# A change to a kernel

A Trainium2 kernel in Tile. Each change is traced through the code before it is run; then its result is given, and at the end why.

## The inputs

From the reference program:

~~~python
D_MODEL = 1024
BATCH = 1
SEQ = 256
DEPTH = 2
CTX_LEN = 256
GRID_W = 64
BRANCH_W = 256
N_BRANCH = 4
CONF_K = 31
SCONV_K = 3
DIFF_HEADS = 4
DIFF_DK = 32
DIFF_DV = 2 * DIFF_DK
RET_HEADS = 4
RET_DK = 32
RET_DV = 2 * RET_DK
RET_CHUNK = 128
Q_BLOCK = 128
ROPE_BASE = 10000.0
N_EXPERTS = 16
N_GROUPS = 4
EXPERTS_PER_GROUP = N_EXPERTS // N_GROUPS
TOP_K = 2
D_FF_EXPERT = 512
MOE_BLOCK = 256
EPS = 1e-6
IN_SPLITS = (2 * BRANCH_W,
             3 * BRANCH_W,
             DIFF_HEADS * 2 * DIFF_DK,
             DIFF_HEADS * 2 * DIFF_DK,
             DIFF_HEADS * DIFF_DV,
             RET_HEADS * RET_DK,
             RET_HEADS * RET_DK,
             RET_HEADS * RET_DV,
             BRANCH_W)
IN_COLS = sum(IN_SPLITS)
kernel_name = 'hybrid_gated_branch_dit_moe'
~~~

The reference program's inputs, by name, type and shape:

~~~text
x: float32 [1, 256, 1024]
c: float32 [1, 1024]
ctx: float32 [1, 256, 1024]
c_ctx: float32 [1024]
w_mod: float32 [2, 1024, 6144]
b_mod: float32 [2, 6144]
g_norm1: float32 [2, 1024]
g_norm2: float32 [2, 1024]
w_in: float32 [2, 1024, 2816]
conv_a_w: float32 [2, 31, 256]
conv_a_b: float32 [2, 256]
conv_a_g: float32 [2, 256]
conv_a_beta: float32 [2, 256]
conv_b_w: float32 [2, 3, 256]
lam_q1: float32 [2, 32]
lam_k1: float32 [2, 32]
lam_q2: float32 [2, 32]
lam_k2: float32 [2, 32]
diff_g: float32 [2, 64]
ret_ld_f: float32 [2, 4]
ret_ld_b: float32 [2, 4]
w_gate: float32 [2, 1024, 4096]
b_gate: float32 [2, 4096]
w_branch: float32 [2, 4, 256, 1024]
w_o: float32 [2, 1024, 1024]
w_router: float32 [1024, 16]
b_router: float32 [16]
w1_e: float32 [2, 16, 1024, 512]
w3_e: float32 [2, 16, 1024, 512]
w2_e: float32 [2, 16, 512, 1024]
g_final: float32 [1024]
~~~

## The kernel

This version passes the check below. Parts that the changes do not touch are left out, as marked.

~~~python
import math
from contextlib import ExitStack, contextmanager
import numpy as np
import concourse.bass as bass
import concourse.tile as tile
from concourse import mybir
from concourse._compat import with_exitstack
F32 = mybir.dt.float32
F32R = mybir.dt.float32r
I32 = mybir.dt.int32
AF = mybir.ActivationFunctionType
OP = mybir.AluOpType
AX = mybir.AxisListType.X
D = 1024
KT = D // 128
SEQ = 256
NTOK = 512
DEPTH = 2
NEXP = 16
EPS = 1e-6
CONV_K = 31
PAD = CONV_K // 2
BRANCHES = (1, 0, 2, 3)
ZCOLS = (256, 0, 384, 128, 1280, 1408, 1536, 1664, None, 2048, 2176, 2560, 2688, 768, 1024, 512, 896, 1152, 640)
SWAP = [(i + 16) % 32 for i in range(32)]
ZS = ((2, 2), (2, 1))
VS = ((2, 2), (2, 2))
GS = ((2, 4), (2, 2))
PAR = {}
# ... lines 30 to 35 left out
NPAR = _n
CST = {}
_n = 0
for _name, _w in (("ident", 128), ("bo64", 128), ("ubef", 128), ("bo2", 2), ("hm", 4), ("rk16", 16), ("rk4", 4),
                  ("erow", 16), ("elow", 256), ("rrow", 14), ("cap0", 14), ("st0", 14), ("cap1", 14), ("st1", 14),
                  ("scap", 2), ("sst", 2), ("sel", 32), ("blk", 16), ("obase", 16), ("cos", 256), ("sin", 256),
                  ("bmask", 256)):
    CST[_name] = (_n, _w)
    _n += _w
NCST = _n
NCST2 = 2 * 512 + 4 * 256
NSTAT = 2
NDYN = NEXP - NSTAT
SCAP = (128,) * NSTAT
DCAP = ((160, 160, 128, 128, 128, 128, 128, 64, 64, 64, 32, 32, 32, 32),
        (128, 128, 64, 64, 64, 64) + (32,) * 8)
SSTART = tuple(128 * i for i in range(NSTAT))
DSTART = tuple(tuple(sum(SCAP) + sum(c[:r]) for r in range(NDYN)) for c in DCAP)
NSLOT = tuple(sum(SCAP) + sum(c) for c in DCAP)
NOVF = (9, 8)
NRAW = (12, 14)
ORDER0 = ("s0", "s1", 13, 0, 12, 1, 11, 2, 10, 3, 9, 4, 8, 5, 7, 6)
ORDER = (ORDER0, ("s0", "s1", 13, 0, 12, 1, 11, 2, 10, 3, 9, 4, 8, 5, 7, 6))
LEAD = (14, 14)
XBUFS = ({128: 3, 64: 3, 32: 6}, {128: 2, 64: 4, 32: 8})
def steps_of(l):
    out, prev = [], None
    for x in ORDER[l]:
        out += [(x, k) for k in range(8)]
        if prev is not None:
            out += [(prev, k) for k in range(8, 12)]
        prev = x
    return out + [(prev, k) for k in range(8, 12)]
BATCH = ((("s0", 0, 128), ("s1", 0, 128)),
# ... lines 70 to 78 left out
def slot_of(l, x):
    return SSTART[int(x[1:])] if isinstance(x, str) else DSTART[l][x]
def cap_of(l, x):
    return SCAP[int(x[1:])] if isinstance(x, str) else DCAP[l][x]
@with_exitstack
def trunk_kernel(ctx: ExitStack, tc: tile.TileContext, x_d, c_d, wmod_d, win_d, wgb_d, wo_d, wexp_d, par_d, cst_d,
                 cst2_d, out_d):
    nc = tc.nc
    V, S, G, PE = nc.vector, nc.scalar, nc.gpsimd, nc.tensor
    per = ctx.enter_context(tc.tile_pool(name="per", bufs=1))
    dram = ctx.enter_context(tc.tile_pool(name="dram", bufs=1, space=bass.MemoryType.DRAM))
    psa = ctx.enter_context(tc.tile_pool(name="psa", bufs=2, space=bass.MemoryType.PSUM))
    extra = {"pool": None, "mm": 0, "aux": 0}
    def ptile(tag):
        extra[tag] += 1
        p = extra["pool"] if extra["pool"] is not None and extra[tag] % 2 else psa
        return p.tile([128, 512], F32, name=tag, tag=tag, bufs=2)
    def pmm():
        return ptile("mm")
    def paux():
        return ptile("aux")
    @contextmanager
    def more_psum(name):
        with tc.tile_pool(name=name, bufs=2, space=bass.MemoryType.PSUM, reuse_waits="tile") as p:
            extra["pool"] = p
            try:
                yield
            finally:
                extra["pool"] = None
    cT = per.tile([128, 8, 2], F32, name="cT")
    nc.sync.dma_start(cT, c_d.rearrange("p (k c) -> p k c", c=2))
    cst = per.tile([128, NCST], F32, name="cst")
    nc.sync.dma_start(cst, cst_d)
    par = []
    for l in range(DEPTH):
        t = per.tile([128, NPAR], F32, name=f"par{l}")
        nc.sync.dma_start(t, par_d[l])
        par.append(t)
    big = ctx.enter_context(tc.tile_pool(name="big", bufs=1))
    xs = dram.tile([128, KT, SEQ], F32, name="xs")
    X = {}
    def load_x(l, chunk):
        X[0] = big.tile([128, KT, NTOK], F32, name="xT", tag="big")
        T = NTOK if l == 0 else SEQ
        src = x_d.rearrange("p (k t) -> p k t", k=KT) if l == 0 else xs
        for k in range(0, KT, chunk):
            nc.sync.dma_start(X[0][:, k:k + chunk, :T], src[:, k:k + chunk])
    load_x(0, 2)
    def C(name):
        o, w = CST[name]
        return cst[:, o:o + w]
    def Pm(l, name):
        o, w = PAR[name]
        return par[l][:, o:o + w]
    ident = C("ident")
    ones = per.tile([128, 128], F32, name="ones")
    V.memset(ones, 1.0)
    neghalf = per.tile([128, 16], F32, name="neghalf")
    V.memset(neghalf, -0.5)
    cs = per.tile([128, 8, 32], F32, name="cs")
    V.memset(cs, 0.0)
    cexp = per.tile([128, 8, 2], F32, name="cexp")
    S.activation(cexp, cT, AF.Exp, scale=-1.0)
    V.tensor_scalar(cexp, cexp, 1.0, None, op0=OP.add)
    V.reciprocal(cexp, cexp)
    V.tensor_mul(cs[:, :, 0:2], cT, cexp)
    modr = [per.tile([128, 48, 2], F32, name=f"mod{l}") for l in range(DEPTH)]
    aff = [per.tile([128, 2, 8, 2], F32, name=f"aff{l}") for l in range(DEPTH)]
    ybuf = dram.tile([NSLOT[0] + 128 * NOVF[0], D], F32, name="ybuf")
    def split(src, hi, lo, scale=None):
        if scale is None:
            S.activation(hi, src, AF.Copy)
            V.tensor_sub(lo, src, hi.bitcast(F32))
        else:
            S.activation(hi, src, AF.Copy, scale=scale)
            V.scalar_tensor_tensor(lo, src, scale, hi.bitcast(F32), op0=OP.mult, op1=OP.subtract)
    def rstd(ps, n, denom, pool):
        v = pool.tile([128, 16], F32, name="rsv", tag="rsv", bufs=2)
        V.tensor_scalar(v[:, :n], ps, 1.0 / denom, EPS, op0=OP.mult, op1=OP.add)
        r = pool.tile([128, 16], F32, name="rsr", tag="rsr", bufs=2)
        G.tensor_tensor(r[:, :n], v[:, :n], neghalf[:, :n], op=OP.pow)
        return r
    def col_rstd(ssq, c0, T, denom, pool):
        n = T // 128
        st = paux()
        for tt in range(n):
            PE.matmul(st[:, tt:tt + 1], lhsT=ssq[:, c0 + tt * 128:c0 + (tt + 1) * 128], rhs=ones[:, 0:1], start=True,
                      stop=True)
        return rstd(st[:, :n], n, denom, pool)
    def row_bcast(r, n):
        bc = paux()
        for tt in range(n):
            PE.matmul(bc[:, tt * 128:(tt + 1) * 128], lhsT=r[:, tt:tt + 1].to_broadcast([128, 128]), rhs=ident,
                      start=True, stop=True)
        return bc
    def token_rstd(ssq, T, denom, pool, c0=0):
        return row_bcast(col_rstd(ssq, c0, T, denom, pool), T // 128)
    def add_sq(ssq, k, c0, T, pool):
        if k == 0:
            S.activation(ssq[:, c0:c0 + T], X[0][:, 0, c0:c0 + T], AF.Square)
        else:
            sq = pool.tile([128, NTOK], F32, name="k2", tag="k2", bufs=7)
            S.activation(sq[:, :T], X[0][:, k, c0:c0 + T], AF.Square)
            V.tensor_add(ssq[:, c0:c0 + T], ssq[:, c0:c0 + T], sq[:, :T])
    def mod_chunk(l, j, raw):
# ... lines 184 to 190 left out
        part = modw[0].tile([128, 512], F32, name="modp", tag="modp", bufs=1)
# ... lines 192 to 199 left out
        if j in (3, 9):
            which = j // 6
            V.scalar_tensor_tensor(aff[l][:, which], modr[l][:, 24 * which + 8:24 * which + 16, :], 1.0,
                                   Pm(l, "g1" if which == 0 else "g2")[:, :, None].to_broadcast([128, 8, 2]),
                                   op0=OP.add, op1=OP.mult)
    per_l = {}
    def expert_raw(l):
        return per_l[l]["raw"].tile([128, 1024], F32, name="eraw", tag="eraw", bufs=NRAW[l])
    def prefetch(l):
        per_l[l]["pre"] = []
        for x, k in steps_of(l)[:NRAW[l]]:
            if not isinstance(x, str):
                break
            r = expert_raw(l)
            nc.sync.dma_start(r, wexp_d[l, int(x[1:]), k])
            per_l[l]["pre"].append(r)
    modw = [None]
    def mixers(l, es_r):
        last = l == DEPTH - 1
        T = SEQ if last else NTOK
        NS = T // SEQ
        lam_init = 0.8 - 0.6 * math.exp(-0.3 * l)
        with ExitStack() as es:
            sp = es.enter_context(tc.tile_pool(name=f"strm{l}", bufs=1, reuse_waits="tile"))
            hp = es.enter_context(tc.tile_pool(name=f"h{l}", bufs=1, reuse_waits="tile"))
            wk = es.enter_context(tc.tile_pool(name=f"wk{l}", bufs=1, reuse_waits="tile"))
            modw[0] = sp
            att_es = ExitStack()
            att = att_es.enter_context(tc.tile_pool(name=f"att{l}", bufs=1, side="right", reuse_waits="tile"))
            def k8(dt=F32, shape=(128, 2048)):
                return att.tile(list(shape), dt, name="k8", tag="k8", bufs=2)
            def k4(shape=(128, 1024)):
                return att.tile(list(shape), F32, name="k4", tag="k4", bufs=4)
            def k2(shape=(128, 512)):
                return wk.tile(list(shape), F32, name="k2", tag="k2", bufs=7)
            def sm(shape):
                return att.tile(list(shape), F32, name="sm", tag="sm", bufs=8)
            def raw():
                return sp.tile([128, 512], F32, name="mraw", tag="mraw", bufs=3)
# ... lines 239 to 241 left out
            def wprep():
                if wseq:
                    src, n = wseq.pop(0)
                    r = sp.tile([128, 1280], F32, name="raw", tag="raw", bufs=4)
                    nc.sync.dma_start(r[:, :n], src)
                    hi = sp.tile([128, 1280], F32R, name="whi", tag="whi", bufs=3)
                    lo = sp.tile([128, 1280], F32R, name="wlo", tag="wlo", bufs=3)
                    split(r[:, :n], hi[:, :n], lo[:, :n])
                    ready.append((hi, lo))
            def wchunk():
                while wseq and len(ready) < 3:
                    wprep()
                return ready.pop(0)
# ... lines 255 to 257 left out
            hH = [hp.tile([128, NTOK], F32R, name="hH", tag="hH", bufs=8) for _ in range(KT)]
            hL = [hp.tile([128, NTOK], F32R, name="hL", tag="hL", bufs=8) for _ in range(KT)]
            A1, sh1 = aff[l][:, 0], modr[l][:, 0:8]
            ssq = k2()
            for c0, n in (((0, NTOK),) if l == 0 else ((0, SEQ), (SEQ, SEQ))):
                for k in range(KT):
                    add_sq(ssq, k, c0, n, wk)
                bc = token_rstd(ssq, n, D, wk, c0)
                for k in range(KT):
                    t = k2()
                    V.tensor_mul(t[:, :n], X[0][:, k, c0:c0 + n], bc[:, :n])
                    hf = k2()
                    for s in range(n // SEQ):
                        sl = slice(s * SEQ, (s + 1) * SEQ)
                        st_ = c0 // SEQ + s
                        S.activation(hf[:, sl], t[:, sl], AF.Identity, scale=A1[:, k, st_:st_ + 1],
                                     bias=sh1[:, k, st_:st_ + 1])
                    split(hf[:, :n], hH[k][:, c0:c0 + n], hL[k][:, c0:c0 + n])
            def mm3(ps, w, xh, xl, kts, n, T_):
                hi, lo = w
                N = len(kts)
                for i, (ws, xs) in enumerate(kts):
                    PE.matmul(ps[:, :T_], lhsT=hi[:, ws], rhs=xh(xs), start=(i == 0), stop=False)
                    PE.matmul(ps[:, :T_], lhsT=hi[:, ws], rhs=xl(xs), start=False, stop=False)
                    PE.matmul(ps[:, :T_], lhsT=lo[:, ws], rhs=xh(xs), start=False, stop=(i == N - 1))
            side = ([], [])
            credit = [0, 0]
            def run_side(*n):
                for i, q in enumerate(side):
                    credit[i] += n[i % len(n)]
                    while credit[i] >= 1:
                        credit[i] -= 1
                        while q and next(q[0], 1):
                            q.pop(0)
            def zchunk(T_, n_side=ZS[l]):
                w = wchunk()
                ps = pmm()
                mm3(ps, w, lambda k: hH[k][:, :T_], lambda k: hL[k][:, :T_],
                    [(slice(k * 128, (k + 1) * 128), k) for k in range(KT)], KT, T_)
                run_side(*n_side)
                return ps
            def ys():
                return (hp.tile([128, 2, T], F32R, name="yH", tag="yH", bufs=2),
                        hp.tile([128, 2, T], F32R, name="yL", tag="yL", bufs=2))
            Y = {}
            if l == 0:
                def mods():
                    for ll, js in ((0, range(4, 12)), (1, range(12))):
                        for j in js:
                            mod_chunk(ll, j, raw)
                            yield
# ... lines 309 to 311 left out
            def run_mod():
                next(mod_gen, None)
            for b in (0, 2, 3):
                Y[b] = None
            upad = k8(shape=(128, 2, NS, SEQ + 2 * PAD))
            V.memset(upad[:, :, :, 0:PAD], 0.0)
            V.memset(upad[:, :, :, PAD + SEQ:], 0.0)
            for c in range(2):
                gt = zchunk(T)
# ... lines 321 to 368 left out
            cos, sin = C("cos"), C("sin")
            def rope(ps, dst, T_):
                z = k2()
                S.activation(z[:, :T_], ps[:, :T_], AF.Copy)
                sh = k2()
                V.stream_shuffle(sh[:, :SEQ], z[:, :SEQ], SWAP)
                G.tensor_mul(sh[:, :SEQ], sh[:, :SEQ], sin)
                V.tensor_mul(dst[:, :SEQ], z[:, :SEQ], cos)
                V.tensor_add(dst[:, :SEQ], dst[:, :SEQ], sh[:, :SEQ])
                if T_ > SEQ:
                    V.tensor_copy(dst[:, SEQ:T_], z[:, SEQ:T_])
            qr = att.tile([128, 2, T], F32, name="qr")
            kr = att.tile([128, 2, NTOK], F32, name="kr")
# ... lines 382 to 384 left out
            for c in range(2):
                rope(zchunk(NTOK), kr[:, c], NTOK)
                run_mod()
            vt = att.tile([128, 4, 512], F32, name="vt")
            vps = [pmm() for _ in range(4)]
# ... lines 390 to 402 left out
            for tt in range(4):
                S.activation(vt[:, tt], vps[tt], AF.Copy)
            def block_stats(src, denom_cols, c, st, n):
                for tt in range(n):
                    PE.matmul(st[:, (tt * 2 + c) * 2:(tt * 2 + c) * 2 + 2], lhsT=src[:, tt * 128:(tt + 1) * 128],
                              rhs=C("bo2"), start=True, stop=True)
            def block_bcast(r, c, n):
                rw = k2((128, n, 2, 64))
                V.tensor_copy(rw, r[:, :4 * n].rearrange("p (t c h) -> p t c h", c=2, h=2)[:, :, c, :, None]
                              .to_broadcast([128, n, 2, 64]))
                bc = paux()
                for tt in range(n):
                    PE.matmul(bc[:, tt * 128:(tt + 1) * 128], lhsT=rw[:, tt].rearrange("p h d -> p (h d)"), rhs=ident,
                              start=True, stop=True)
                return bc
            def retention():
# ... lines 419 to 421 left out
                M = k8(shape=(128, 4, 2, SEQ))
# ... lines 423 to 445 left out
                    V.scalar_tensor_tensor(Sbd[:, i], ps[:, :256], 32 ** -0.5, C("bmask"), op0=OP.mult, op1=OP.mult)
# ... lines 447 to 496 left out
            def attention():
# ... lines 498 to 505 left out
                lamc = att.tile([128, 2], F32, name="lamc")
# ... lines 507 to 512 left out
                for s in range(NS):
# ... lines 514 to 516 left out
                    for c in range(2):
                        po = paux()
                        for hh in range(2):
# ... lines 520 to 525 left out
                            for qt in range(2):
                                e = k4((128, 2, NTOK))
                                mx = sm((128, 2))
                                Z = sm((128, 2))
# ... lines 530 to 577 left out
            rq = att.tile([128, NTOK], F32, name="rq")
            rk = att.tile([128, NTOK], F32, name="rk")
# ... lines 580 to 583 left out
            rgs = att.tile([128, 2, T], F32, name="rgs")
# ... lines 585 to 612 left out
            acc = big.tile([128, KT, T], F32, name="acc", tag="big")
            bg_ = Pm(l, "bgate")
            hbg = wk.tile([128, 32], F32, name="hbg")
            V.tensor_scalar(hbg, bg_, 0.5, None, op0=OP.mult)
            for bi, br in enumerate(BRANCHES):
                while Y[br] is None:
                    run_side(1)
                if bi == 3:
                    run_side(10 ** 6)
                    att_es.close()
                    rl = es_r.enter_context(tc.tile_pool(name=f"rl{l}", bufs=1, side="right", reuse_waits="tile"))
                    per_l[l] = {"ssq": rl.tile([128, T], F32, name="ssq2"), "lg": rl.tile([128, T], F32, name="lg"),
                                "wr": rl.tile([128, KT, 2, 16], F32, name="wr2"),
                                "lc": rl.tile([128, 2, 16], F32, name="lc"),
                                "raw": es_r.enter_context(tc.tile_pool(name=f"eraw{l}", bufs=1, side="right",
# ... lines 628 to 660 left out
            mH = [hp.tile([128, T], F32R, name="hH", tag="hH", bufs=8) for _ in range(KT)]
            mL = [hp.tile([128, T], F32R, name="hL", tag="hL", bufs=8) for _ in range(KT)]
# ... lines 663 to 682 left out
    def moe(l):
        last = l == DEPTH - 1
        T = SEQ if last else NTOK
        NT = T // 128
        NS = T // SEQ
        OV0 = NSLOT[l]
        batches = BATCH[l]
        with ExitStack() as es:
            if not last:
                es.enter_context(more_psum(f"psm{l}"))
            else:
                pacc = es.enter_context(tc.tile_pool(name="pacc", bufs=1, space=bass.MemoryType.PSUM, reuse_waits="tile"))
            rt = es.enter_context(tc.tile_pool(name=f"rt{l}", bufs=1, reuse_waits="tile"))
            ep = es.enter_context(tc.tile_pool(name=f"ep{l}", bufs=1, reuse_waits="tile"))
            ovi = rt.tile([128, 32], I32, name="ovi")
            eidi = rt.tile([128, NDYN], I32, name="eidi")
            slf = rt.tile([128, NT, 2], F32, name="slf")
            w12 = rt.tile([128, NT, 2], F32, name="w12")
            widx = rt.tile([128, NT, 2], I32, name="widx")
            hTH = [rt.tile([128, D], F32R, name="hTH", tag="hTH", bufs=NT) for _ in range(NT)]
            hTL = [rt.tile([128, D], F32R, name="hTL", tag="hTL", bufs=NT) for _ in range(NT)]
            with ExitStack() as es2:
                rp = es2.enter_context(tc.tile_pool(name=f"rp{l}", bufs=1, reuse_waits="tile"))
# ... lines 706 to 713 left out
                def R(w, n=NT):
                    cnt_[0] += 1
                    return rp.tile([128, n, w], F32, name=f"r{cnt_[0]}")
# ... lines 717 to 728 left out
                mx = rp.tile([128, NT * 4, 2], F32, name="mx")
                mn = rp.tile([128, NT * 4, 2], F32, name="mn")
# ... lines 731 to 733 left out
                def fl(t):
                    return t.rearrange("p t g -> p (t g)")
# ... lines 736 to 740 left out
                def first_max(val, w, rk):
                    m_ = R(1)
                    V.tensor_reduce(m_[:, :, 0], val, axis=AX, op=OP.max)
                    e_ = R(w)
                    V.tensor_tensor(e_, val, m_.to_broadcast([128, NT, w]), op=OP.is_equal)
                    V.tensor_tensor(e_, e_, C(rk)[:, None, :].to_broadcast([128, NT, w]), op=OP.mult)
                    V.tensor_reduce(m_[:, :, 0], e_, axis=AX, op=OP.max)
                    V.tensor_tensor(e_, e_, m_.to_broadcast([128, NT, w]), op=OP.is_equal)
                    return e_
# ... lines 750 to 757 left out
                A_ = R(16)
# ... lines 759 to 763 left out
                car = rp.tile([128, NT + 1, 16], F32, name="car")
                V.memset(car[:, 0], 0.0)
                for tt in range(NT):
                    V.tensor_add(car[:, tt + 1], car[:, tt], pp[:, 128 + tt * 16:128 + tt * 16 + 16])
                pos = R(16)
                V.tensor_add(pos, pp[:, :NT * 16].rearrange("p (t e) -> p t e", e=16), car[:, :NT])
                cnt = car[:, NT]
                W14 = [128, NDYN, NDYN]
                key = rp.tile([128, NDYN], F32, name="key")
                V.scalar_tensor_tensor(key, cnt[:, NSTAT:], 16.0, C("erow")[:, NSTAT:], op0=OP.mult, op1=OP.subtract)
                cmp = rp.tile(W14, F32, name="cmp")
                V.tensor_tensor(cmp, key[:, None, :].to_broadcast(W14), key[:, :, None].to_broadcast(W14), op=OP.is_gt)
                rank = rp.tile([128, NDYN], F32, name="rank")
                V.tensor_reduce(rank, cmp, axis=AX, op=OP.add)
                ro = rp.tile(W14, F32, name="ro")
                V.tensor_tensor(ro, rank[:, :, None].to_broadcast(W14), C("rrow")[:, None, :].to_broadcast(W14),
                                op=OP.is_equal)
                cap = rp.tile([128, 16], F32, name="cap")
                sta = rp.tile([128, 16], F32, name="sta")
# ... lines 783 to 786 left out
                ov = rp.tile([128, 16], F32, name="ov")
                V.tensor_sub(ov, cnt, cap)
                nb = rp.tile([128, 16], F32, name="nb")
# ... lines 790 to 792 left out
                inc2 = rp.tile([128, 16, 16], F32, name="inc2")
                V.tensor_tensor(inc2, nb[:, None, :].to_broadcast([128, 16, 16]),
                                C("elow").rearrange("p (a b) -> p a b", a=16), op=OP.mult)
                incl = rp.tile([128, 16], F32, name="incl")
                V.tensor_reduce(incl, inc2, axis=AX, op=OP.add)
                V.tensor_sub(ov, incl, nb)
                V.scalar_tensor_tensor(ov, ov, 128.0, cap, op0=OP.mult, op1=OP.subtract)
                V.scalar_tensor_tensor(ov, ov, float(OV0), sta, op0=OP.add, op1=OP.subtract)
                ge = R(16)
                V.tensor_tensor(ge, pos, cap[:, None, :].to_broadcast(W16), op=OP.is_ge)
                V.tensor_tensor(ge, ge, ov[:, None, :].to_broadcast(W16), op=OP.mult)
                V.tensor_add(pos, pos, ge)
                V.tensor_tensor(pos, pos, sta[:, None, :].to_broadcast(W16), op=OP.add)
                for i, oh in enumerate((oh1, oh2)):
                    V.tensor_mul(ge, oh, pos)
                    V.tensor_reduce(slf[:, :, i], ge, axis=AX, op=OP.add)
                V.tensor_copy(widx, slf)
                eidf = rp.tile([128, NDYN], F32, name="eidf")
                V.tensor_tensor(cmp, ro, C("erow")[:, NSTAT:, None].to_broadcast(W14), op=OP.mult)
                V.tensor_reduce(eidf, cmp.rearrange("p e r -> p r e"), axis=AX, op=OP.add)
                V.tensor_copy(eidi, eidf)
# ... lines 814 to 817 left out
                den = R(1)
                V.tensor_add(den[:, :, 0], ws[:, :, 0], ws[:, :, 1])
                V.reciprocal(den, den)
                V.tensor_tensor(w12, ws, den.to_broadcast([128, NT, 2]), op=OP.mult)
                ev = rp.tile([128, 16, 16], F32, name="ev")
                V.tensor_tensor(ev, incl[:, None, :].to_broadcast([128, 16, 16]),
                                C("blk")[:, :, None].to_broadcast([128, 16, 16]), op=OP.is_le)
                ovf = rp.tile([128, 32], F32, name="ovf")
                V.memset(ovf, 0.0)
# ... lines 827 to 830 left out
                for b in range(2):
                    h2 = []
                    for k in range(4 * b, 4 * b + 4):
                        t = rp.tile([128, T], F32, name="t2", tag="t2", bufs=2)
                        V.tensor_mul(t, X[0][:, k, :T], bc[:, :T])
                        h = rp.tile([128, T], F32, name="h2", tag="h2", bufs=5)
# ... lines 837 to 847 left out
            wk2 = es.enter_context(tc.tile_pool(name=f"wm{l}", bufs=1, reuse_waits="tile"))
            xin = {}
            comb = {}
            def onehot(fill, n):
                sl = wk2.tile([128, 256], F32, name="sl", tag="sl", bufs=1)
                fill(sl)
                oh = rt.tile([128, NT, 256], F32R, name="oh", tag="oh", bufs=1)
                ow = None
                if last:
                    ow = rt.tile([128, NT, 256], F32, name="ow", tag="ow", bufs=1)
                for tt in range(NT):
                    t = wk2.tile([128, 256], F32, name="oht", tag="oht", bufs=1)
                    if last:
                        V.tensor_scalar(t[:, :n], sl[:, :n], slf[:, tt, 0:1], w12[:, tt, 0:1], op0=OP.is_equal,
                                        op1=OP.mult)
                        V.tensor_scalar(ow[:, tt, :n], sl[:, :n], slf[:, tt, 1:2], w12[:, tt, 1:2], op0=OP.is_equal,
                                        op1=OP.mult)
                        V.tensor_add(ow[:, tt, :n], ow[:, tt, :n], t[:, :n])
                        V.tensor_scalar(oh[:, tt, :n], ow[:, tt, :n], 0.0, None, op0=OP.is_gt)
                    else:
                        V.tensor_scalar(t[:, :n], sl[:, :n], slf[:, tt, 0:1], None, op0=OP.is_equal)
                        V.scalar_tensor_tensor(oh[:, tt, :n], sl[:, :n], slf[:, tt, 1:2], t[:, :n], op0=OP.is_equal,
                                               op1=OP.add)
                return oh, ow
            def unit(ow, u):
                tp = paux()
                for tt in range(NT):
                    PE.transpose(tp[:, tt * 128:(tt + 1) * 128], ow[:, tt, u * 128:(u + 1) * 128], ident)
                w = wk2.tile([128, 1], F32, name="wsl", tag="wsl", bufs=6)
                V.tensor_reduce(w, tp[:, :T], axis=AX, op=OP.add)
                o = wk2.tile([128, T], F32R, name="ohs", tag="ohs", bufs=6)
                V.tensor_scalar(o, tp[:, :T], 0.0, None, op0=OP.is_gt)
                return w, o
            xbufs = XBUFS[l]
            free = dict(xbufs)
            def xtiles(n):
                if n == 128:
                    return (wk2.tile([128, KT, 128], F32R, name="xh", tag="xh", bufs=xbufs[n]),
                            wk2.tile([128, KT, 128], F32R, name="xl", tag="xl", bufs=xbufs[n]))
                return (wk2.tile([128, KT, n], F32, name=f"xf{n}", tag=f"xf{n}", bufs=xbufs[n]),)
            def gather_x(oh, n, dst):
                per = 512 // n
                for d in range(0, KT, per):
# ... lines 891 to 905 left out
            def batch(b):
                es_ = batches[b]
                def fill(sl):
                    o = i = 0
                    while i < len(es_):
                        st = slot_of(l, es_[i][0]) + es_[i][1]
                        n = es_[i][2]
                        i += 1
                        while i < len(es_) and slot_of(l, es_[i][0]) + es_[i][1] == st + n:
                            n += es_[i][2]
                            i += 1
                        G.iota(sl[:, o:o + n], pattern=[[1, n]], base=st, channel_multiplier=0,
                               allow_small_or_imprecise_dtypes=True)
                        o += n
                oh, ow = onehot(fill, 256)
                yield 0
                dst, o = [], 0
                for x, s0, n in es_:
# ... lines 924 to 938 left out
            def wsplit(r):
                hi = ep.tile([128, 1024], F32R, name="whi", tag="whi", bufs=3)
                lo = ep.tile([128, 1024], F32R, name="wlo", tag="wlo", bufs=3)
                split(r, hi, lo)
                return hi, lo
            later = []
            def combine(ysrc, w, o):
                yh = wk2.tile([128, D], F32R, name="yh", tag="yh", bufs=1)
                yl = wk2.tile([128, D], F32R, name="yl", tag="yl", bufs=1)
# ... lines 948 to 951 left out
                def mms():
                    for d in range(KT):
                        for t in (yh, yl):
                            PE.matmul(acc[d // 2][:, (d % 2) * 256:(d % 2) * 256 + 256],
                                      lhsT=t[:, d * 128:(d + 1) * 128], rhs=o, start=False, stop=False,
                                      skip_group_check=True)
# ... lines 958 to 960 left out
            def parts_of(x):
                n = cap_of(l, x)
                return [(0, n)] if n <= 128 else [(0, 128), (128, n - 128)]
            def up(x, parts, k, r, hl):
# ... lines 965 to 985 left out
                if k == KT - 1:
                    if "p1" in e:
                        u = e["u"] = wk2.tile([128, 512], F32, name="u", tag="u", bufs=3)
                        S.activation(u, e["p1"], AF.Silu)
                        V.tensor_mul(u, u, e["p3"])
                    if "small" in e:
                        s0, n, ps = e["small"]
                        w = 8 * n
                        us = e["us"] = wk2.tile([64, 512], F32, name="u", tag="u", bufs=3)
                        S.activation(us[:, :w], ps[0:64, :w], AF.Silu)
                        V.tensor_mul(us[:, :w], us[:, :w], ps[64:128, :w])
            def turn(x):
                e = est[x]
                if "u" in e:
# ... lines 1000 to 1002 left out
                    uh = e["uh"] = wk2.tile([128, 4, 128], F32R, name="uh", tag="uh", bufs=2)
                    ul = e["ul"] = wk2.tile([128, 4, 128], F32R, name="ul", tag="ul", bufs=2)
                    S.activation(uh.rearrange("p k t -> p (k t)"), tp, AF.Copy)
                    V.tensor_sub(ul.rearrange("p k t -> p (k t)"), tp, uh.rearrange("p k t -> p (k t)").bitcast(F32))
                if "us" in e:
# ... lines 1008 to 1012 left out
                    uf = e["uf"] = wk2.tile([128, 4, n], F32, name="uf", tag=f"uf{n}", bufs=2)
# ... lines 1014 to 1044 left out
            def expert(x, get, parts, put):
                for k in range(12):
                    if k == 8:
                        turn(x)
                    r = get(k)
                    hl = wsplit(r) if parts[0][1] == 128 else None
                    if k < 8:
                        up(x, parts, k, r, hl)
                    else:
                        down(x, k - 8, r, hl, put)
            def put_l0(x, s0, n, ps):
                y = wk2.tile([n, D], F32, name="y", tag="y", bufs=2)
# ... lines 1057 to 1071 left out
            def put_l1(x, s0, n, ps):
# ... lines 1073 to 1076 left out
                if (b, u) not in ystack:
                    ystack[b, u] = [wk2.tile([128, D], F32, name="ys", tag="ys", bufs=2), 0]
# ... lines 1079 to 1090 left out
            if last:
                acc = [pacc.tile([128, 512], F32, name=f"acc{i}") for i in range(4)]
                zr = wk2.tile([128, 128], F32R, name="zr")
# ... lines 1094 to 1119 left out
            def advance():
                if not cur:
                    cur.append(batch(waiting[0]))
                if next(cur[0], 1):
                    cur.clear()
                    waiting.pop(0)
            def fits(b):
                return all(sum(e[2] == w for e in batches[b]) <= free[w] for w in free)
# ... lines 1128 to 1156 left out
            with tc.For_i(0, n_ovf, 1) as it:
                eid = nc.sync.value_load(ovi[0:1, bass.ds(it, 1)], min_val=0, max_val=NEXP - 1)
                ovreg[0] = OV0 + it * 128
                def fill(sl):
                    ob = wk2.tile([128, 1], F32, name="ob")
                    V.tensor_copy(ob, C("obase")[:, bass.ds(it, 1)])
                    G.iota(sl[:, :128], pattern=[[1, 128]], base=OV0, channel_multiplier=0,
                           allow_small_or_imprecise_dtypes=True)
                    V.tensor_scalar(sl[:, :128], sl[:, :128], ob, None, op0=OP.add)
# ... lines 1166 to 1171 left out
                def get(j):
                    r = expert_raw(l)
                    nc.sync.dma_start(r, wexp_d[l][bass.ds(eid, 1), j].rearrange("a p f -> (a p) f"))
                    return r
# ... lines 1176 to 1179 left out
            if last:
                for i in range(4):
                    PE.matmul(acc[i], lhsT=zr, rhs=hTH[0][:, :512], start=False, stop=True, skip_group_check=True)
                for m in range(KT):
                    V.scalar_tensor_tensor(X[0][:, m, :SEQ], acc[m // 2][:, (m % 2) * 256:(m % 2) * 256 + 256],
                                           modr[l][:, 40 + m, 0:1], X[0][:, m, :SEQ], op0=OP.mult, op1=OP.add)
            else:
                for tt in range(NT):
                    g = []
                    for i in range(2):
                        y = wk2.tile([128, D], F32, name="y", tag="y", bufs=2)
                        G.indirect_dma_start(out=y, out_offset=None, in_=ybuf[:, :],
                                             in_offset=bass.IndirectOffsetOnAxis(ap=widx[:, tt, i:i + 1], axis=0))
                        g.append(y)
                    V.tensor_scalar(g[1], g[1], w12[:, tt, 1:2], None, op0=OP.mult)
                    V.scalar_tensor_tensor(g[0], g[0], w12[:, tt, 0:1], g[1], op0=OP.mult, op1=OP.add)
                    for b in range(2):
                        tp = paux()
                        for k in range(4):
                            PE.transpose(tp[:, k * 128:(k + 1) * 128], g[0][:, (4 * b + k) * 128:(4 * b + k + 1) * 128],
                                         ident)
                        for k in range(4):
                            m = 4 * b + k
                            sl = slice(tt * 128, (tt + 1) * 128)
                            V.scalar_tensor_tensor(X[0][:, m, sl], tp[:, k * 128:(k + 1) * 128],
                                                   modr[l][:, 40 + m, tt // 2:tt // 2 + 1], X[0][:, m, sl], op0=OP.mult,
                                                   op1=OP.add)
    for l in range(DEPTH):
# ... lines 1208 to 1211 left out
        if l < DEPTH - 1:
            nc.sync.dma_start(xs, X[0][:, :, :SEQ])
    with ExitStack() as es:
        fp = es.enter_context(tc.tile_pool(name="fin", bufs=1))
        ssq = fp.tile([128, SEQ], F32, name="ssqf")
        for k in range(KT):
            add_sq(ssq, k, 0, SEQ, fp)
        bc = token_rstd(ssq, SEQ, D, fp)
        ot = fp.tile([128, KT, SEQ], F32, name="ot")
# ... lines 1221 to 1224 left out
def _constants():
# ... lines 1226 to 1229 left out
    def put(name, v):
        o, w = CST[name]
        cst[:, o:o + w] = v
# ... lines 1233 to 1251 left out
    pos = np.where((p % 16 < 8)[:, None], (t // 64)[None, :], (t % 64)[None, :]).astype(f)
    ang = pos * inv[p % 8][:, None]
    put("cos", np.cos(ang))
    put("sin", np.where((p % 32 < 16)[:, None], -np.sin(ang), np.sin(ang)))
    put("bmask", p[:, None] // 32 == t[None, :] // 64)
    j = (np.arange(2)[None, :, None] * 128 + p[:, None, None])
    i = t[None, None, :]
# ... lines 1259 to 1261 left out
    return cst, np.concatenate([dp, dm, ps], axis=1).astype(f)
def _layout(inp):
# ... lines 1264 to 1270 left out
    def chunk(w):
        return w.reshape(DEPTH, KT, 128, 128).transpose(0, 2, 1, 3).reshape(DEPTH, 128, 1024)
# ... lines 1273 to 1291 left out
    def put(name, v):
        o, w_ = PAR[name]
        par[:, :, o:o + w_] = v
    def vec(v):
        return v.reshape(DEPTH, -1, 128).transpose(0, 2, 1)
# ... lines 1297 to 1304 left out
    put("dg", np.tile(a["diff_g"], (1, 2))[:, :, None])
# ... lines 1306 to 1319 left out
def build(arrays):
    import concourse.bacc as bacc
    nc = bacc.Bacc("TRN2", target_bir_lowering=False, num_devices=1)
    aps = [nc.dram_tensor(n, v.shape, mybir.dt.from_np(v.dtype), kind="ExternalInput").ap() for n, v in arrays.items()]
    out = nc.dram_tensor("out_d", (128, KT * SEQ), F32, kind="ExternalOutput").ap()
    with tile.TileContext(nc) as tc:
        trunk_kernel(tc, *aps, out)
    return nc
def kernel(**inputs):
    from concourse.bass_utils import run_bass_kernel_spmd
    arrays = _layout(inputs)
    r = run_bass_kernel_spmd(build(arrays), [arrays], core_ids=[0])
    o = r.results[0]["out_d"].reshape(128, KT, SEQ)
    return np.ascontiguousarray(o.transpose(2, 1, 0).reshape(1, SEQ, D))
~~~

## The check

Each version is built for the chip and then run in the instruction-level simulator with its race detector on. The run must end, and the outputs must be finite and agree with the reference within bounds. A version can fail by a data race, a semaphore race, a deadlock, NaN or inf, wrong values, a read of memory that it has not written, or a refusal by the build. The simulator fills memory that was never written with NaN and refuses most reads of bytes that still belong to an earlier tile. Tile gives a tile its slot at its first write; tiles of one tag take their slots in the order in which the code first writes them, while other ready work may be reordered; a deadlock over slots is found when the kernel is built.

## Change 1, to the kernel above

~~~diff
--- before.py
+++ after.py
@@ -39,7 +39,7 @@
 for _name, _w in (("ident", 128), ("bo64", 128), ("ubef", 128), ("bo2", 2), ("hm", 4), ("rk16", 16), ("rk4", 4),
                   ("erow", 16), ("elow", 256), ("rrow", 14), ("cap0", 14), ("st0", 14), ("cap1", 14), ("st1", 14),
                   ("scap", 2), ("sst", 2), ("sel", 32), ("blk", 16), ("obase", 16), ("cos", 256), ("sin", 256),
-                  ("bmask", 256)):
+                  ("bmask", 256), ("iota", 128)):
     CST[_name] = (_n, _w)
     _n += _w
 NCST = _n
@@ -203,6 +203,7 @@
                                    Pm(l, "g1" if which == 0 else "g2")[:, :, None].to_broadcast([128, 8, 2]),
                                    op0=OP.add, op1=OP.mult)
     per_l = {}
+    route = []
     def expert_raw(l):
         return per_l[l]["raw"].tile([128, 1024], F32, name="eraw", tag="eraw", bufs=NRAW[l])
     def prefetch(l):
@@ -258,11 +259,8 @@
             hH = [hp.tile([128, NTOK], F32R, name="hH", tag="hH", bufs=8) for _ in range(KT)]
             hL = [hp.tile([128, NTOK], F32R, name="hL", tag="hL", bufs=8) for _ in range(KT)]
             A1, sh1 = aff[l][:, 0], modr[l][:, 0:8]
-            ssq = k2()
-            for c0, n in (((0, NTOK),) if l == 0 else ((0, SEQ), (SEQ, SEQ))):
-                for k in range(KT):
-                    add_sq(ssq, k, c0, n, wk)
-                bc = token_rstd(ssq, n, D, wk, c0)
+            def norm1(c0, n, r):
+                bc = row_bcast(r, n // 128)
                 for k in range(KT):
                     t = k2()
                     V.tensor_mul(t[:, :n], X[0][:, k, c0:c0 + n], bc[:, :n])
@@ -273,6 +271,58 @@
                         S.activation(hf[:, sl], t[:, sl], AF.Identity, scale=A1[:, k, st_:st_ + 1],
                                      bias=sh1[:, k, st_:st_ + 1])
                     split(hf[:, :n], hH[k][:, c0:c0 + n], hL[k][:, c0:c0 + n])
+                    if k % 2:
+                        yield
+            def stream(s):
+                gy = []
+                for t in range(2):
+                    tt = 2 * s + t
+                    w, ix = route[0][0][:, tt], route[0][1][:, tt]
+                    g = k8(shape=(128, 2, D))
+                    for i in range(2):
+                        nc.gpsimd.indirect_dma_start(out=g[:, i], out_offset=None, in_=ybuf[:, :],
+                                                     in_offset=bass.IndirectOffsetOnAxis(ap=ix[:, i:i + 1], axis=0))
+                    S.activation(g[:, 1], g[:, 1], AF.Copy, scale=w[:, 1:2])
+                    V.scalar_tensor_tensor(g[:, 0], g[:, 0], w[:, 0:1], g[:, 1], op0=OP.mult, op1=OP.add)
+                    gy.append(g)
+                    yield
+                c0 = s * SEQ
+                st = [paux(), paux()]
+                for m in range(KT):
+                    if m % 2 == 0:
+                        tp = pmm()
+                        for i in range(4):
+                            PE.transpose(tp[:, i * 128:(i + 1) * 128],
+                                         gy[i % 2][:, 0, (m + i // 2) * 128:(m + i // 2 + 1) * 128], ident)
+                    V.scalar_tensor_tensor(X[0][:, m, c0:c0 + SEQ], tp[:, (m % 2) * SEQ:(m % 2) * SEQ + SEQ],
+                                           modr[0][:, 40 + m, s:s + 1], X[0][:, m, c0:c0 + SEQ], op0=OP.mult, op1=OP.add)
+                    sq = k2()
+                    S.activation(sq[:, :SEQ], X[0][:, m, c0:c0 + SEQ], AF.Square)
+                    for t in range(2):
+                        PE.matmul(st[t][:, 0:1], lhsT=sq[:, t * 128:(t + 1) * 128], rhs=ones[:, 0:1], start=(m == 0),
+                                  stop=(m == KT - 1))
+                    if m % 2:
+                        yield
+                if s == 0:
+                    nc.sync.dma_start(xs, X[0][:, :, :SEQ])
+                v = wk.tile([128, 16], F32, name="rsv", tag="rsv", bufs=2)
+                for t in range(2):
+                    V.tensor_scalar(v[:, t:t + 1], st[t][:, 0:1], 1.0 / D, EPS, op0=OP.mult, op1=OP.add)
+                r = wk.tile([128, 16], F32, name="rsr", tag="rsr", bufs=2)
+                G.tensor_tensor(r[:, :2], v[:, :2], neghalf[:, :2], op=OP.pow)
+                yield
+                yield from norm1(c0, SEQ, r)
+            early = iter(())
+            if l == 0:
+                ssq = k2()
+                for k in range(KT):
+                    add_sq(ssq, k, 0, NTOK, wk)
+                for _ in norm1(0, NTOK, col_rstd(ssq, 0, NTOK, D, wk)):
+                    pass
+            else:
+                for _ in stream(0):
+                    pass
+                early = stream(1)
             def mm3(ps, w, xh, xl, kts, n, T_):
                 hi, lo = w
                 N = len(kts)
@@ -282,7 +332,11 @@
                     PE.matmul(ps[:, :T_], lhsT=lo[:, ws], rhs=xh(xs), start=False, stop=(i == N - 1))
             side = ([], [])
             credit = [0, 0]
+            def run_early(n):
+                for _ in range(n):
+                    next(early, None)
             def run_side(*n):
+                run_early(3)
                 for i, q in enumerate(side):
                     credit[i] += n[i % len(n)]
                     while credit[i] >= 1:
@@ -290,6 +344,8 @@
                         while q and next(q[0], 1):
                             q.pop(0)
             def zchunk(T_, n_side=ZS[l]):
+                if T_ > SEQ:
+                    run_early(100)
                 w = wchunk()
                 ps = pmm()
                 mm3(ps, w, lambda k: hH[k][:, :T_], lambda k: hL[k][:, :T_],
@@ -386,6 +442,7 @@
                 rope(zchunk(NTOK), kr[:, c], NTOK)
                 run_mod()
             vt = att.tile([128, 4, 512], F32, name="vt")
+            run_early(100)
             vps = [pmm() for _ in range(4)]
             for j in range(4):
                 hi, lo = wchunk()
@@ -697,8 +754,9 @@
             ovi = rt.tile([128, 32], I32, name="ovi")
             eidi = rt.tile([128, NDYN], I32, name="eidi")
             slf = rt.tile([128, NT, 2], F32, name="slf")
-            w12 = rt.tile([128, NT, 2], F32, name="w12")
-            widx = rt.tile([128, NT, 2], I32, name="widx")
+            w12 = per.tile([128, NT, 2], F32, name=f"w12{l}")
+            widx = per.tile([128, NT, 2], I32, name=f"widx{l}")
+            route.append((w12, widx))
             hTH = [rt.tile([128, D], F32R, name="hTH", tag="hTH", bufs=NT) for _ in range(NT)]
             hTL = [rt.tile([128, D], F32R, name="hTL", tag="hTL", bufs=NT) for _ in range(NT)]
             with ExitStack() as es2:
@@ -768,6 +826,11 @@
                 pos = R(16)
                 V.tensor_add(pos, pp[:, :NT * 16].rearrange("p (t e) -> p t e", e=16), car[:, :NT])
                 cnt = car[:, NT]
+                oh0 = rt.tile([128, NT, 256], F32R, name="oh", tag="oh", bufs=1)
+                for tt in range(NT):
+                    for i in range(NSTAT):
+                        V.tensor_scalar(oh0[:, tt, i * 128:(i + 1) * 128], C("iota"), pos[:, tt, i:i + 1],
+                                        A_[:, tt, i:i + 1], op0=OP.is_equal, op1=OP.mult)
                 W14 = [128, NDYN, NDYN]
                 key = rp.tile([128, NDYN], F32, name="key")
                 V.scalar_tensor_tensor(key, cnt[:, NSTAT:], 16.0, C("erow")[:, NSTAT:], op0=OP.mult, op1=OP.subtract)
@@ -801,10 +864,11 @@
                 ge = R(16)
                 V.tensor_tensor(ge, pos, cap[:, None, :].to_broadcast(W16), op=OP.is_ge)
                 V.tensor_tensor(ge, ge, ov[:, None, :].to_broadcast(W16), op=OP.mult)
-                V.tensor_add(pos, pos, ge)
-                V.tensor_tensor(pos, pos, sta[:, None, :].to_broadcast(W16), op=OP.add)
+                slot = R(16)
+                V.tensor_add(slot, pos, ge)
+                V.tensor_tensor(slot, slot, sta[:, None, :].to_broadcast(W16), op=OP.add)
                 for i, oh in enumerate((oh1, oh2)):
-                    V.tensor_mul(ge, oh, pos)
+                    V.tensor_mul(ge, oh, slot)
                     V.tensor_reduce(slf[:, :, i], ge, axis=AX, op=OP.add)
                 V.tensor_copy(widx, slf)
                 eidf = rp.tile([128, NDYN], F32, name="eidf")
@@ -819,6 +883,15 @@
                 V.tensor_add(den[:, :, 0], ws[:, :, 0], ws[:, :, 1])
                 V.reciprocal(den, den)
                 V.tensor_tensor(w12, ws, den.to_broadcast([128, NT, 2]), op=OP.mult)
+                ow0 = None
+                if last:
+                    V.tensor_mul(ge, A_, s_)
+                    V.tensor_tensor(ge, ge, den.to_broadcast(W16), op=OP.mult)
+                    ow0 = rt.tile([128, NT, 256], F32, name="ow", tag="ow", bufs=1)
+                    for tt in range(NT):
+                        for i in range(NSTAT):
+                            V.tensor_scalar(ow0[:, tt, i * 128:(i + 1) * 128], C("iota"),
+                                            pos[:, tt, i:i + 1], ge[:, tt, i:i + 1], op0=OP.is_equal, op1=OP.mult)
                 ev = rp.tile([128, 16, 16], F32, name="ev")
                 V.tensor_tensor(ev, incl[:, None, :].to_broadcast([128, 16, 16]),
                                 C("blk")[:, :, None].to_broadcast([128, 16, 16]), op=OP.is_le)
@@ -917,7 +990,7 @@
                         G.iota(sl[:, o:o + n], pattern=[[1, n]], base=st, channel_multiplier=0,
                                allow_small_or_imprecise_dtypes=True)
                         o += n
-                oh, ow = onehot(fill, 256)
+                oh, ow = (oh0, ow0) if b == 0 else onehot(fill, 256)
                 yield 0
                 dst, o = [], 0
                 for x, s0, n in es_:
@@ -1183,34 +1256,11 @@
                 for m in range(KT):
                     V.scalar_tensor_tensor(X[0][:, m, :SEQ], acc[m // 2][:, (m % 2) * 256:(m % 2) * 256 + 256],
                                            modr[l][:, 40 + m, 0:1], X[0][:, m, :SEQ], op0=OP.mult, op1=OP.add)
-            else:
-                for tt in range(NT):
-                    g = []
-                    for i in range(2):
-                        y = wk2.tile([128, D], F32, name="y", tag="y", bufs=2)
-                        G.indirect_dma_start(out=y, out_offset=None, in_=ybuf[:, :],
-                                             in_offset=bass.IndirectOffsetOnAxis(ap=widx[:, tt, i:i + 1], axis=0))
-                        g.append(y)
-                    V.tensor_scalar(g[1], g[1], w12[:, tt, 1:2], None, op0=OP.mult)
-                    V.scalar_tensor_tensor(g[0], g[0], w12[:, tt, 0:1], g[1], op0=OP.mult, op1=OP.add)
-                    for b in range(2):
-                        tp = paux()
-                        for k in range(4):
-                            PE.transpose(tp[:, k * 128:(k + 1) * 128], g[0][:, (4 * b + k) * 128:(4 * b + k + 1) * 128],
-                                         ident)
-                        for k in range(4):
-                            m = 4 * b + k
-                            sl = slice(tt * 128, (tt + 1) * 128)
-                            V.scalar_tensor_tensor(X[0][:, m, sl], tp[:, k * 128:(k + 1) * 128],
-                                                   modr[l][:, 40 + m, tt // 2:tt // 2 + 1], X[0][:, m, sl], op0=OP.mult,
-                                                   op1=OP.add)
     for l in range(DEPTH):
         with ExitStack() as es_r:
             with more_psum(f"psb{l}"):
                 mixers(l, es_r)
             moe(l)
-        if l < DEPTH - 1:
-            nc.sync.dma_start(xs, X[0][:, :, :SEQ])
     with ExitStack() as es:
         fp = es.enter_context(tc.tile_pool(name="fin", bufs=1))
         ssq = fp.tile([128, SEQ], F32, name="ssqf")
@@ -1254,6 +1304,7 @@
     put("cos", np.cos(ang))
     put("sin", np.where((p % 32 < 16)[:, None], -np.sin(ang), np.sin(ang)))
     put("bmask", p[:, None] // 32 == t[None, :] // 64)
+    put("iota", np.broadcast_to(p, (128, 128)))
     j = (np.arange(2)[None, :, None] * 128 + p[:, None, None])
     i = t[None, None, :]
     dp = np.maximum(i - j, 0).reshape(128, 512)
~~~

### Trace

1. The diff, in order.
- `CST` gains `("iota", 128)`, so the `cst` tile grows by 512 bytes per partition.
- `route = []` is a new list shared by `moe` and `mixers`.
- The norm loop becomes the generator `norm1(c0, n, r)`, which yields after each odd `k`. It uses `k2`, `paux`, `hH`, `hL`.
- `stream(s)` is new. It makes two gathers into each of two `k8` tiles, holds two `paux` tiles, takes four `pmm` tiles, updates `X[0]`, stores `xs`, computes the rstd, then runs `norm1`.
- `early` is empty at layer 0. At layer 1 `stream(0)` runs whole, and `stream(1)` is left for later.
- `run_side` starts with `run_early(3)`. `zchunk` with `T_ > SEQ`, and the point before `vps`, drain it.
- `w12` and `widx` move from `rt` to `per` with a name per layer.
- `oh0` and `ow0` are built early from `iota`, `pos`, `A_`, `ge`. `slot` replaces the in-place `pos`. Batch 0 uses `oh0, ow0`.
- The combine at the end of layer 0's `moe` and the `xs` store after it are removed. `put("iota", ...)` fills the constant.

2. `iota`: is it written before it is read? `put("iota", np.broadcast_to(p, (128, 128)))` gives 0..127 along the free axis if `p` is the length-128 arange that `put("bmask", p[:, None] // 32 == ...)` implies. `cst` is loaded by DMA at the start. That closes.

3. `pos` and `slot`: `oh0` needs the position inside an expert. `pos` is no longer overwritten, because `V.tensor_add(slot, pos, ge)` writes a fresh `R(16)`. For `i` = 0 the column is expert 0 and slots 0..127; for `i` = 1 it is expert 1 and slots 128..255, which is `SSTART = (0, 128)`. A token with `pos >= 128` matches no `iota` value, so overflow is left out. `A_` masks tokens that did not choose the expert. Layer 0's printed first batch is `("s0", 0, 128), ("s1", 0, 128)`; layer 1's is left out. `ow0` uses `A_ * s_ * den`; the definition of `s_` is left out.

4. `w12`, `widx`: they are read in layer 1's `stream`, after layer 0's `rt` has closed. The tiles are now in `per`, which lives to the end, and `route[0]` is layer 0's pair, appended first. The index columns `ix[:, i:i + 1]` are `[128, 1]`, as before. The lifetime question closes.

5. `stream(0)` alone. It runs before any layer 1 `k8` other than its own. g for t=0 takes one `k8` slot, g for t=1 the other. `k8` is `att.tile(..., tag="k8", bufs=2)`, and `(128, 2, D)` is 8192 bytes, equal to `(128, 2048)`. Transposes with m = 0, 2, 4, 6 read `gy[i % 2]`: i = 0, 1 fill columns 0..255 with block m for both tokens tiles, i = 2, 3 fill 256..511 with block m+1. The consumer reads `(m % 2) * SEQ`. That is right. After m = 7 both g tiles are released. The `st` tiles hold one accumulation group each in separate PSUM tiles, so no `start` clears the other's bits. `stream(0)` finishes.

6. `stream(1)` now interleaves with code that follows. The next `k8` user in code order is `upad = k8(shape=(128, 2, NS, SEQ + 2 * PAD))`, followed at once by `V.memset(upad[:, :, :, 0:PAD], 0.0)`. With a slot given at the first write, `upad` takes one of the two `k8` slots. Then `for c in range(2): gt = zchunk(T)` starts, with `T = SEQ`.

7. First `zchunk`, by hand. `T_ > SEQ` is false, so nothing drains. `ps1 = pmm()`, `mm3` reads `hH[k][:, :256]`, then `run_side` calls `run_early(3)`:
- trip 1: g0 = k8, gathers, yield. g0 takes the second slot.
- trip 2: g1 = k8, gathers, yield. This is a third live `k8` tile for two slots.
- trip 3: two `paux`, then m = 0: `tp1 = pmm()`, transposes of `gy[0]` and `gy[1]`; m = 1; yield.
Can g1 get a slot? One option is g0's release, but g0 is read by the transposes for m = 0 to 6, and each group of four also reads g1. `tp1` cannot complete before g1 is written, nor can the later ones. So g0 is not released before g1 exists. The other option is `upad`'s release.

8. When is `upad` released? After its last accessor. It has two chunks in its second dimension, and `ZCOLS` begins `(256, 0, 384, 128)`: gate and value columns for c = 0, then for c = 1, so four `zchunk` calls feed it. The bodies (lines 321 to 368) are left out, but the shape, the loop and those columns put c = 1's half of `upad` behind the third and fourth chunk's `ps`, and the convolution behind that.

9. Could the scheduler issue those chunks ahead of the blocked gather? Their `hH` half is ready from `stream(0)`, so data does not stop them. PSUM order is the question. `ptile` alternates the pools by `extra[tag] % 2`. The `mm` order in code is: ps1 (pool x), tp1 (y), and in the second chunk ps2 (x), then `run_early(3)` gives m = 2, 4, 6: tp2 (y), tp3 (x), tp4 (y). Third chunk: ps3 (x), fourth: ps4 (y). Tiles of one tag are first written in code order, so ps3 in pool x comes after tp3, and ps4 in y after tp4. A hidden extra `pmm` in the loop would shift the parity, but tp2, tp3, tp4 are consecutive and cover both pools before ps3 either way.

10. The cycle, then: g1 waits for `upad`'s slot. `upad`'s release waits for its c = 1 writers, which read ps3 and ps4. ps3 waits for tp3's first write. tp3's transposes read g1. Nothing outside the loop can break it, since `bufs=2` is unchanged in the diff and both `k8` and `upad` share tag `"k8"` of `att`.

11. Other places, briefly. `st` holds one `aux` slot in each pool for `stream(1)`; with g1 stuck it never advances. Later `norm1` writes columns 256..511 of `hH`, disjoint from the `:256` reads. `xs` is stored under `s == 0` after `X[0]`'s first half is updated, before `acc` reuses tag `big`; Tile orders that. `S.activation(..., scale=w[:, 1:2])` is a legal `[128, 1]` pointer scale, which the Trainium skill's ScalarE page describes. Space grows by about 0.6 KiB in `per`; the total cannot be formed from the printed lines.

12. Weighing. Arithmetic, lifetimes and operands hold where printed. The fault met first is the slot cycle of steps 7 to 10: three live `k8` tiles on two slots, with the release of `upad` behind PSUM tiles ordered after transposes of the missing tile. It does not depend on schedule. The forecast is a deadlock over slots reported when the kernel is built; the remaining doubt is the left-out conformer lines and the space total.

Verdict before the run: it deadlocks (chance of passing: 7 in 100).

### Result

The version deadlocked.

~~~text
DeadlockException: Deadlock detected!
Tile k8_8046 (needed by I-8049, InstDMACopy from kernel.py::283) is waiting for a slot of tag 'k8' (without tag= or offset=, a tile's tag is its name) of pool 'att1' (bufs=2); all of that tag's slots are held by k8_7991, k8_8037.
Tile mm_8120 (needed by I-8121, InstMatmult from kernel.py::295) is waiting for a slot of tag 'mm' (without tag= or offset=, a tile's tag is its name) of pool 'psb1' (bufs=2); all of that tag's slots are held by mm_8012, mm_8080.
Tile mm_8135 (needed by I-8136, InstMatmult from kernel.py::295) is waiting for a slot of tag 'mm' (without tag= or offset=, a tile's tag is its name) of pool 'psa' (bufs=2); all of that tag's slots are held by mm_8057, mm_8105.
Tile whi_8218 (needed by I-8220, InstActivation from kernel.py::150) is waiting for a slot of tag 'whi' (without tag= or offset=, a tile's tag is its name) of pool 'strm1' (bufs=3); all of that tag's slots are held by whi_8008, whi_8076, whi_8153.
Tile raw_8406 (needed by I-8407, InstDMACopy from kernel.py::247) is waiting for a slot of tag 'raw' (without tag= or offset=, a tile's tag is its name) of pool 'strm1' (bufs=4); all of that tag's slots are held by raw_8216, raw_8274, raw_8319, raw_8362.
If the tiles on a line above must be live at the same time, raise bufs= for their tag or give some of them another tag.
  line 1382, in kernel: r = run_bass_kernel_spmd(build(arrays), [arrays], core_ids=[0])
  line 1376, in build: with tile.TileContext(nc) as tc:
~~~

## Trying a fix

Steps 7 to 10 found it: k8_8046 is stream(1)'s second gather tile, k8_8037 its first, and k8_7991 upad. mm_8120 and mm_8135 are tp3 and tp4. The repair takes `k4` tiles, two per token tile, so upad shares no tag with them and the interleaving stays.

~~~diff
--- before.py
+++ after.py
@@ -279,11 +279,11 @@
                     tt = 2 * s + t
                     w, ix = route[0][0][:, tt], route[0][1][:, tt]
-                    g = k8(shape=(128, 2, D))
+                    g = [k4(), k4()]
                     for i in range(2):
-                        nc.gpsimd.indirect_dma_start(out=g[:, i], out_offset=None, in_=ybuf[:, :],
+                        nc.gpsimd.indirect_dma_start(out=g[i], out_offset=None, in_=ybuf[:, :],
                                                      in_offset=bass.IndirectOffsetOnAxis(ap=ix[:, i:i + 1], axis=0))
-                    S.activation(g[:, 1], g[:, 1], AF.Copy, scale=w[:, 1:2])
-                    V.scalar_tensor_tensor(g[:, 0], g[:, 0], w[:, 0:1], g[:, 1], op0=OP.mult, op1=OP.add)
-                    gy.append(g)
+                    S.activation(g[1], g[1], AF.Copy, scale=w[:, 1:2])
+                    V.scalar_tensor_tensor(g[0], g[0], w[:, 0:1], g[1], op0=OP.mult, op1=OP.add)
+                    gy.append(g[0])
                     yield
                 c0 = s * SEQ
@@ -294,5 +294,5 @@
                         for i in range(4):
                             PE.transpose(tp[:, i * 128:(i + 1) * 128],
-                                         gy[i % 2][:, 0, (m + i // 2) * 128:(m + i // 2 + 1) * 128], ident)
+                                         gy[i % 2][:, (m + i // 2) * 128:(m + i // 2 + 1) * 128], ident)
                     V.scalar_tensor_tensor(X[0][:, m, c0:c0 + SEQ], tp[:, (m % 2) * SEQ:(m % 2) * SEQ + SEQ],
                                            modr[0][:, 40 + m, s:s + 1], X[0][:, m, c0:c0 + SEQ], op0=OP.mult, op1=OP.add)
~~~

Each stream needs four `k4` tiles, exactly bufs=4, and the two second halves fall free once combined. The first run_early(3) writes all four, the next finishes the transposes, so upad no longer stands in the way. No slot is added. The risks are left-out conformer users of `k4`, `k2` or `mm`, the order of `mm` tiles around ps1, and a value or space fault that the deadlock hid. A pass is more likely than not. Chance of passing: 73 in 100.

The patched version passed the check.

The run confirms that moving the gathers off `k8` lets the version pass; the patched version was not run on a chip. It cures the fault and keeps the interleaving. It gives up `k4` slots: until the second halves are combined, the stream holds all four, and the left-out branch lines may want some. Naming mm_8120 and mm_8135 as tp3 and tp4 rests on a count across left-out lines, so it is only likely.

## Why change 1 failed

A tile waits until a slot of its tag is free, and a tag with `bufs=2` cannot serve a third tile when neither of the first two can be released before the third is written. The rule comes from the message's line on tag `k8`. Before the change the combine ended inside layer 0's `moe`, with its two `y` tiles in `wk2`. No gather tile was then live beside `upad`.

On a chip. The build stops while the instructions are being ordered, so no program exists and nothing reaches a chip.

The trace in hindsight. Steps 6 and 7 decided it: `upad` plus two `g` tiles on two `k8` slots. Step 7's conclusion that g0 is not released holds, but its reason has a gap: a transpose of `gy[0]` does not read `gy[1]`. The release is held up because in each `tp` tile the second transpose of `gy[0]` (i = 2) comes behind one of `gy[1]` (i = 1) in TensorE's queue order; the third and fourth `tp` tiles also get no `mm` slot.

Step 10 gives a wrong link: "tp3's transposes read g1" as the reason its first write is blocked. Its transposes for i = 0 and 2 read `gy[0]`, and i = 0 comes first. The likely tp3 instead waits for a `psb1` slot, held by what the count makes the first two chunk tiles. Why those stay held is not shown; likely their readers' `k2` tiles come after `sq`, which needs a finished `tp`. The `psa` pool is the one filled by half-done `tp` tiles.

Step 8 rested on left-out lines for the release of `upad`. The pass shows that this interleaving works once the gathers take no `k8` slot, but not which reader frees `upad`. It also settles the doubt about space.

To carry over. When a generator is resumed inside another stage's loop, count the live tiles of each shared tag at each resumption, including tiles that the outer stage keeps across the loop. Then check, by code order per tag, whether their release lies behind the generator's own unfinished tiles.
